# Loading experts 2 and 3 of x straight into fp16 by a casting DMA, in place of an fp32 load and a ScalarE cast

A Trainium2 kernel in Tile, reviewed for correctness before it was run.

## The reference

~~~python
import numpy as np
def setup_inputs():
    n_experts, capacity, hidden, expert_hidden = 8, 256, 512, 2048
    return {
        "x": np.random.randn(n_experts, capacity, hidden).astype(np.float32),
        "w1": np.random.randn(n_experts, hidden, expert_hidden).astype(np.float32),
        "w2": np.random.randn(n_experts, expert_hidden, hidden).astype(np.float32),
        "b1": np.random.randn(n_experts, expert_hidden).astype(np.float32),
        "b2": np.random.randn(n_experts, hidden).astype(np.float32),
    }
def reference(x: np.ndarray, w1: np.ndarray, w2: np.ndarray,
              b1: np.ndarray, b2: np.ndarray) -> np.ndarray:
    h = np.matmul(x, w1) + b1[:, np.newaxis, :]
    h = np.maximum(h, 0)
    return (np.matmul(h, w2) + b2[:, np.newaxis, :]).astype(np.float32)
import numpy as _np_drawn
_drawn = setup_inputs
def setup_inputs():
    _np_drawn.random.seed(5911908)
    return _drawn()
~~~

## The kernel before

This version passed the check below.

~~~python
from contextlib import ExitStack
import concourse.bass as bass
import concourse.tile as tile
from concourse import bass_utils, mybir
from concourse._compat import with_exitstack
@with_exitstack
def kernel_body(
    ctx: ExitStack,
    tc: tile.TileContext,
    x: bass.AP,
    w1: bass.AP,
    w2: bass.AP,
    b1: bass.AP,
    b2: bass.AP,
    out: bass.AP,
):
    nc = tc.nc
    fp32 = mybir.dt.float32
    fp16 = mybir.dt.float16
    relu_of = mybir.ActivationFunctionType.Relu
    E, T, H = x.shape
    M = w1.shape[2]
    P = 128
    nTB = T // P
    nKC = H // P
    nJ = M // P
    B = 32
    nB = P // B
    LAG = 3
    NW = 3
    NX = 4
    NH = LAG + 1
    NPH = 4
    GROUPS = {0: 4, 4: 2}
    GROUP_OF = {f + i: (f, n) for f, n in GROUPS.items() for i in range(n)}
    FIRST = {0: 1, 1: 1, 2: 2, 4: 4}
    X_OF = {f + i: (f, n, i) for f, n in FIRST.items() for i in range(n)}
    CUT = {E - 2: nJ // 2, E - 1: 11 * nJ // 16}
    nQ = 2
    QJ = nJ // nQ
    ENDS = nTB * nQ
    def sb(name, shape, dt=fp16):
        return nc.alloc_sbuf_tensor(name, shape, dt).ap()
    w1_f = sb("w1sb", [P, NW * nKC * M + nJ])
    w1_sb = w1_f[:, 0 : NW * nKC * M].rearrange("p (n kc m) -> p n kc m", n=NW, kc=nKC)
    w2_sb = sb("w2sb", [P, NW, nJ, H])
    hT = sb("hTsb", [P, NH, nJ, T])
    xT = sb("xTsb", [P, NX, nKC, T])
    x16 = {f: sb(f"x16_{f}", [P, n * nTB, H]) for f, n in FIRST.items()}
    grouped = {f: sb(f"outg{f}", [P, n * nTB, H], fp32) for f, n in GROUPS.items()}
    pair = [sb(f"pair{i}", [P, nTB, H], fp32) for i in range(2)]
    b2_sb = sb("b2sb", [1, E * H])
    b1_rows = sb("b1rows", [E * nB, M // nB], fp32)
    b1T = sb("b1T", [P, nJ * B + nB - 1], fp32)
    ident = sb("ident", [P, P])
    ones1 = sb("ones1", [1, P])
    steps = hT[:, NH - 1, 0 : B * B // T, :].rearrange("p a (n c) -> p (a n) c", c=B)
    steps_turned = hT[:, NH - 1, B * B // T : 2 * B * B // T, :].rearrange(
        "p a (n c) -> p (a n) c", c=B)
    ph = [nc.alloc_psum_tensor(f"ph{i}", [P, 512], fp32).ap() for i in range(NPH)]
    po = nc.alloc_psum_tensor("po", [P, 2, nTB, 512], fp32).ap()
    def sem(name):
        return nc.alloc_semaphore(name)
    s_x = sem("s_x")
    s_w1 = [sem(f"s_w1_{i}") for i in range(NW)]
    s_w2 = {(e, h): sem(f"s_w2_{e}_{h}") for e in range(E) for h in range(2 if e in CUT else 1)}
    s_out = {e: sem(f"s_out{e}") for e in (0, 4, E - 2)}
    memsets = sem("memsets")
    turned_steps = sem("turned_steps")
    made_ident = sem("made_ident")
    halves = sem("halves")
    pt_full = sem("pt_full")
    b1T_full = sem("b1T_full")
    cast = sem("cast")
    xT_full = sem("xT_full")
    w1_in = sem("w1_in")
    w2_in = sem("w2_in")
    ph_full = sem("ph_full")
    ph_free = sem("ph_free")
    po_full = sem("po_full")
    po_free_a = sem("po_free_a")
    po_free_d = sem("po_free_d")
    def rows_of(e):
        return P // GROUP_OF[e][1] if e in GROUP_OF else P
    def x_rows(e):
        return FIRST[X_OF[e][0]] * nTB
    def relu(e, j):
        rows = rows_of(e)
        R = x_rows(e)
        to, columns = hT[:, e % NH, j, :], ph[j % NPH][:, 0:T]
        if T // rows > R:
            m = T // rows // R
            to = to.rearrange("p (m r i) -> p m r i", m=m, r=R)
            columns = columns.rearrange("p (r i m) -> p m r i", r=R, m=m)
        else:
            m = R // (T // rows)
            to = to.rearrange("p (r i m) -> p r i m", m=m, i=rows // m)
            columns = columns.rearrange("p (m r i) -> p r i m", m=m, i=rows // m)
        at = j * B + e * nB + nB - 1
        return nc.scalar.activation(
            out=to, in_=columns, func=relu_of, bias=b1T[:, at : at + 1], scale=1.0)
    def result(e):
        if e in GROUP_OF:
            first, n = GROUP_OF[e]
            return grouped[first], (e - first) * (P // n), P // n, n
        return pair[e - (E - 2)], 0, P, 1
    def evict(e, lo, hi, k, copy):
        t, at, rows, split = result(e)
        return copy(
            out=t.rearrange("p (tb s) h -> p tb s h", s=split)[at : at + rows, lo:hi, k, :],
            in_=po[k * rows : (k + 1) * rows, e % 2, lo:hi, 0:H])
    def scalar_from(e):
        return 0 if e in GROUP_OF else nTB // 2
    def out_of(first, n):
        return out[first : first + n].rearrange("e (p r) h -> (e p) r h", r=n * nTB)
    x32 = {e: pair[e] for e in range(2)}
    x32[2] = grouped[0][:, 0 : FIRST[2] * nTB, :]
    def w1_of(e):
        return w1[e].rearrange("(p kc) m -> p kc m", kc=nKC)
    def x_of(first):
        n = FIRST[first]
        return x[first : first + n].rearrange("e (p r) h -> (e p) r h", r=n * nTB)
    def run_sync():
        s = nc.sync
        for step in range(E + LAG):
            if step < E:
                s.wait_ge(s_w1[step % NW], 16 * (step // NW + 1 + (step % NW == 1)))
                s.sem_inc(w1_in, 1)
            if step >= LAG:
                e = step - LAG
                for h in range(2):
                    if (e, h) in s_w2:
                        s.wait_ge(s_w2[e, h], 16)
                    s.sem_inc(w2_in, nQ // 2)
                    if e == E - 1 and h == 0:
                        s.wait_ge(po_free_a, E)
                        s.wait_ge(po_free_d, E)
                        s.dma_start(out=out_of(E - 2, 1), in_=pair[0]).then_inc(s_out[E - 2], 16)
    def run_gpsimd():
        g = nc.gpsimd
        def load_w1(e):
            if e >= NW:
                g.wait_ge(ph_full, nJ * (e - NW + 1))
            g.dma_start(out=w1_sb[:, e % NW], in_=w1_of(e)).then_inc(s_w1[e % NW], 16)
        def load_w2(e):
            if e >= NW:
                g.wait_ge(po_full, ENDS * (e - NW + 1))
            src = w2[e].rearrange("(p j) h -> p j h", j=nJ)
            cuts = (0, CUT[e], nJ) if e in CUT else (0, nJ)
            for h, (lo, hi) in enumerate(zip(cuts, cuts[1:])):
                g.dma_start(
                    out=w2_sb[:, e % NW, lo:hi], in_=src[:, lo:hi]).then_inc(s_w2[e, h], 16)
        load_w1(0)
        g.dma_start(
            out=b2_sb, in_=b2.rearrange("e h -> (e h)").rearrange("(o f) -> o f", o=1),
        ).then_inc(s_w1[1], 16)
        g.memset(steps, 0.0).then_inc(memsets, 1)
        g.memset(ident, 0.0).then_inc(memsets, 1)
        g.memset(ones1, 1.0).then_inc(memsets, 1)
        g.wait_ge(memsets, 1)
        g.memset(steps.rearrange("p n c -> p (n c)")[:, :: B + 1], 1.0).then_inc(memsets, 1)
        for step in range(1, E + LAG):
            if step < E:
                if step == 4:
                    g.dma_start(out=x16[step], in_=x_of(step)).then_inc(s_x, 16)
                load_w1(step)
            if step == NW - 1:
                tc.wait_critical_data_deps()
            if step >= LAG:
                load_w2(step - LAG)
        g.wait_ge(s_w2[E - 1, 0], 16)
        for first in sorted(GROUPS, reverse=True):
            done = 1 + first + GROUPS[first]
            g.wait_ge(po_free_a, done)
            g.dma_start(out=out_of(first, GROUPS[first]), in_=grouped[first]).then_inc(
                s_out[first], 16)
    def run_scalar():
        a = nc.scalar
        for e in range(2):
            a.copy(out=x16[e], in_=x32[e]).then_inc(halves, 1)
        a.wait_ge(turned_steps, 1)
        marks = {0: (ph_free, NPH), 1: (po_free_a, 1), nB - 1: (made_ident, 1)}
        for b in range(nB):
            part = slice(b * B, (b + 1) * B)
            ins = a.copy(out=ident[part, part], in_=steps_turned[part, :, 0])
            if b in marks:
                ins.then_inc(*marks[b])
        for e in range(2):
            a.wait_ge(pt_full, e + 1)
            a.copy(
                out=xT[:, e],
                in_=ph[2 + e].bitcast(fp16).rearrange("p (kc t) -> p kc t", kc=nKC),
            ).then_inc(xT_full, 1)
        a.copy(out=x16[2], in_=x32[2]).then_inc(cast, 1)
        a.wait_ge(b1T_full, 1)
        for step in range(E + LAG):
            if step < E:
                for j in range(nJ):
                    a.wait_ge(ph_full, nJ * step + j + 1)
                    relu(step, j).then_inc(ph_free, 1)
            if step >= LAG:
                e = step - LAG
                a.wait_ge(po_full, ENDS * (e + 1))
                for k in range(result(e)[3]):
                    ins = evict(e, scalar_from(e), nTB, k, a.copy)
                ins.then_inc(po_free_a, 1)
    def run_vector():
        v = nc.vector
        v.wait_ge(memsets, 4)
        v.transpose(out=steps_turned, in_=steps).then_inc(turned_steps, 1)
        for b in range(nB):
            ins = v.transpose(
                out=b1T[b * B : (b + 1) * B, nB - 1 - b : nB - 1 - b + nJ * B],
                in_=b1_rows.rearrange("r (i j) -> r j i", j=nJ))
            if b == 0:
                ins.then_inc(po_free_d, 1 + len(GROUP_OF))
        ins.then_inc(b1T_full, 1)
        def turn(e):
            first, n, at = X_OF[e]
            R, wide = n * nTB, P // n
            if at == 0:
                v.wait_ge(*((cast, 1) if first == 2 else (s_x, 16)))
            if e >= NX:
                v.wait_ge(ph_full, nJ * (e - NX + 1))
            to = xT[:, e % NX].rearrange("p kc (r i) -> p kc r i", r=R)
            for half in range(wide // B):
                p0 = at * wide + half * B
                for b in range(nB):
                    src = x16[first][p0 : p0 + B, :, b * (H // nB) : (b + 1) * (H // nB)]
                    ins = v.transpose(
                        out=to[b * B : (b + 1) * B, :, :, half * B : (half + 1) * B],
                        in_=src.rearrange("p r (i kc) -> p kc r i", kc=nKC))
            ins.then_inc(xT_full, 1)
        turn(2)
        turn(3)
        for e in range(E):
            if e + NX < E:
                turn(e + NX)
            if scalar_from(e):
                v.wait_ge(po_full, ENDS * (e + 1) - 1)
                for k in range(result(e)[3]):
                    ins = evict(e, 0, scalar_from(e), k, v.tensor_copy)
                ins.then_inc(po_free_d, 1)
    def run_tensor():
        t = nc.tensor
        t.wait_ge(made_ident, 1)
        for e in range(2):
            t.wait_ge(halves, e + 1)
            pt = ph[2 + e].bitcast(fp16).rearrange("p (kc r i) -> p kc r i", kc=nKC, r=nTB)
            for r in range(nTB):
                rows = x16[e][:, r, :].rearrange("p (i kc) -> p kc i", kc=nKC)
                for kc in range(nKC):
                    ins = t.transpose(out=pt[:, kc, r, :], in_=rows[:, kc, :], identity=ident)
            ins.then_inc(pt_full, 1)
        t.wait_ge(xT_full, 2)
        mult, mod, least = (getattr(mybir.AluOpType, n) for n in ("mult", "python_mod", "min"))
        xT_f = xT.rearrange("p n kc t -> p (n kc t)")
        w2_f = w2_sb.rearrange("p n j h -> p (n j h)")
        hT_f = hT.rearrange("p n j t -> p (n j t)")
        po_f = po.rearrange("p n tb h -> p (n tb h)")
        names = ("due", "w1_at", "x_at", "due2", "w2_at", "h_at", "o_at", "b_at", "next_e", "all_h", "next_s")
        due, w1_at, x_at, due2, w2_at, h_at, o_at, b_at, next_e, all_h, next_s = (
            t.alloc_register(n) for n in names)
        t.reg_mov(x_at, 0)
        for r in (w1_at, due2, w2_at, h_at, o_at, b_at, next_e):
            t.reg_add(r, x_at, 0)
        t.reg_add(due, x_at, 2)
        t.reg_add(next_s, x_at, 1)
        def val(r, top, low=0):
            return t.snap(r, min_val=low, max_val=top)
        def turn_over(r, by, size):
            t.reg_add(r, r, by)
            t.reg_alu(r, r, size, mod)
        def ahead(*aps, weights=False):
            t.keepalive_nop([t.lower_ap(ap, for_matmul_weights=weights) for ap in aps])
        def w1_cols(at, i, kc):
            return w1_f[:, bass.ds(at + (kc * M + i), M)].rearrange(
                "p (q j) -> p q j", j=nJ)[:, :, 0]
        with t.Fori(0, E + LAG) as s:
            with t.If(s < E):
                turn = val(next_s, E, 1)
                t.wait_ge(w1_in, turn)
                t.wait_ge(xT_full, turn)
                t.reg_add(next_s, next_s, 1)
                x_e = val(x_at, (NX - 1) * nKC * T)
                x_cols = [xT_f[:, bass.ds(x_e + kc * T, T)] for kc in range(nKC)]
                ahead(*x_cols[0:2])
                ahead(*x_cols[2:4])
                with t.Fori(0, nJ // NPH):
                    w1_j = val(w1_at, (NW - 1) * nKC * M + nJ - NPH)
                    for i in range(NPH):
                        if i % 2 == 0:
                            t.wait_ge(ph_free, val(due, E * nJ, 1))
                        for kc in range(nKC):
                            if kc % 2 == 0:
                                ahead(w1_cols(w1_j, i, kc), w1_cols(w1_j, i, kc + 1), weights=True)
                            if i % 2 == 1 and kc == nKC - 1:
                                t.reg_add(due, due, 2)
                            ins = t.matmul(
                                out=ph[i][:, 0:T],
                                lhsT=w1_cols(w1_j, i, kc),
                                rhs=x_cols[kc],
                                start=(kc == 0),
                                stop=(kc == nKC - 1),
                            )
                        ins.then_inc(ph_full, 1)
                    t.reg_add(w1_at, w1_at, NPH)
                turn_over(w1_at, nKC * M - nJ, NW * nKC * M)
                turn_over(x_at, nKC * T, NX * nKC * T)
            with t.If(s >= LAG):
                o = val(o_at, nTB * 512)
                b_e = val(b_at, (E - 1) * H)
                for tb in range(nTB):
                    t.matmul(
                        out=po_f[:, bass.ds(o + tb * 512, H)],
                        lhsT=ones1,
                        rhs=b2_sb[0:1, bass.ds(b_e, H)],
                        start=True,
                        stop=False,
                        skip_group_check=True,
                    )
                with t.Fori(0, nQ):
                    t.reg_add(due2, due2, 1)
                    t.wait_ge(w2_in, val(due2, nQ * E, 1))
                    w_e = val(w2_at, (NW * nJ - QJ) * H)
                    h_e = val(h_at, (NH * nJ - QJ) * T)
                    for tb in range(nTB):
                        for j in range(QJ):
                            ins = t.matmul(
                                out=po_f[:, bass.ds(o + tb * 512, H)],
                                lhsT=hT_f[:, bass.ds(h_e + (j * T + tb * P), P)],
                                rhs=w2_f[:, bass.ds(w_e + j * H, H)],
                                start=False,
                                stop=(j == QJ - 1),
                                skip_group_check=True,
                            )
                        ins.then_inc(po_full, 1)
                    turn_over(w2_at, QJ * H, NW * nJ * H)
                    turn_over(h_at, QJ * T, NH * nJ * T)
                turn_over(o_at, nTB * 512, 2 * nTB * 512)
                t.reg_add(b_at, b_at, H)
                t.reg_add(next_e, next_e, 1)
                t.reg_alu(all_h, next_e, nJ, mult)
                t.reg_add(all_h, all_h, nJ + NPH)
                t.reg_alu(all_h, all_h, E * nJ + NPH, least)
                done, turned = val(next_e, E, 1), val(all_h, E * nJ + NPH, 1)
                t.wait_ge(po_free_a, done)
                t.wait_ge(po_free_d, done)
                t.wait_ge(ph_free, turned)
    def first_loads():
        for to, rows in (
            (x32[0], x_of(0)),
            (x32[1], x_of(1)),
            (b1_rows, b1.rearrange("e (b i) -> (e b) i", b=nB)),
            (x32[2], x_of(2)),
        ):
            tc.keep_in_program_order(nc.sync.dma_start(out=to, in_=rows))
    first_loads()
    with tc.tile_critical(sync_engine=mybir.EngineType.Pool, no_gpsimd_drain=True):
        run_gpsimd()
        run_sync()
        run_scalar()
        run_vector()
        run_tensor()
        nc.sync.wait_ge(po_free_a, 1 + E)
        nc.sync.wait_ge(po_free_d, 1 + E)
    last = tc.keep_in_program_order(nc.sync.dma_start(out=out_of(E - 1, 1), in_=pair[1]))
    with tc.issue_after(last.ins):
        landed = nc.sync.alloc_register("landed")
        nc.sync.reg_mov(landed, 16)
        whole = nc.sync.snap(landed, min_val=1, max_val=16)
        for done in s_out.values():
            nc.sync.wait_ge(done, whole)
        nc.sync.sem_inc(w1_in, 1)
_INS = ['x', 'w1', 'w2', 'b1', 'b2']
_OUTS = [((8, 256, 512), 'float32')]
def kernel(**inputs):
    import numpy as _np
    import concourse.bacc as _bacc
    import concourse.tile as _tile
    from concourse import mybir as _mybir
    from concourse.bass_utils import run_bass_kernel_spmd as _run
    nc = _bacc.Bacc("TRN2", target_bir_lowering=False, num_devices=1)
    arrays, args = {}, []
    for name in _INS:
        a = _np.ascontiguousarray(inputs[name])
        if a.dtype.kind in "iu":
            a = a.astype(_np.int64)
        arrays[f"in_{name}_dram"] = a
        args.append(nc.dram_tensor(f"in_{name}_dram", a.shape, _mybir.dt.from_np(a.dtype), kind="ExternalInput").ap())
    for i, (shape, dtype) in enumerate(_OUTS):
        dt = _mybir.dt.from_np(_np.dtype(dtype))
        args.append(nc.dram_tensor(f"out_{i}_dram", shape, dt, kind="ExternalOutput").ap())
    with _tile.TileContext(nc) as tc:
        kernel_body(tc, *args)
    r = _run(nc, [arrays], core_ids=[0])
    got = tuple(r.results[0][f"out_{i}_dram"] for i in range(len(_OUTS)))
    return got[0]
~~~

## The change

The input of experts 2 and 3 used to arrive in fp32 in the `grouped[0]` buffer through the sync queue, and ScalarE then cast it into `x16[2]`. The new version lets the gpsimd queue load it directly into `x16[2]` with a cast during the DMA, as was already done for experts 4 to 7. ScalarE loses one large copy before its first relu, and the `cast` semaphore goes away. VectorE now waits on `s_x` for both loads, at 16 for the first and 32 for the second.

~~~diff
--- before.py
+++ after.py
@@ -70,9 +70,8 @@
     made_ident = sem("made_ident")
     halves = sem("halves")
     pt_full = sem("pt_full")
     b1T_full = sem("b1T_full")
-    cast = sem("cast")
     xT_full = sem("xT_full")
     w1_in = sem("w1_in")
     w2_in = sem("w2_in")
     ph_full = sem("ph_full")
@@ -160,9 +159,9 @@
         g.wait_ge(memsets, 1)
         g.memset(steps.rearrange("p n c -> p (n c)")[:, :: B + 1], 1.0).then_inc(memsets, 1)
         for step in range(1, E + LAG):
             if step < E:
-                if step == 4:
+                if step in FIRST and step > 1:
                     g.dma_start(out=x16[step], in_=x_of(step)).then_inc(s_x, 16)
                 load_w1(step)
             if step == NW - 1:
                 tc.wait_critical_data_deps()
@@ -190,9 +189,8 @@
             a.copy(
                 out=xT[:, e],
                 in_=ph[2 + e].bitcast(fp16).rearrange("p (kc t) -> p kc t", kc=nKC),
             ).then_inc(xT_full, 1)
-        a.copy(out=x16[2], in_=x32[2]).then_inc(cast, 1)
         a.wait_ge(b1T_full, 1)
         for step in range(E + LAG):
             if step < E:
                 for j in range(nJ):
@@ -218,9 +216,9 @@
         def turn(e):
             first, n, at = X_OF[e]
             R, wide = n * nTB, P // n
             if at == 0:
-                v.wait_ge(*((cast, 1) if first == 2 else (s_x, 16)))
+                v.wait_ge(s_x, 16 if first == 2 else 32)
             if e >= NX:
                 v.wait_ge(ph_full, nJ * (e - NX + 1))
             to = xT[:, e % NX].rearrange("p kc (r i) -> p kc r i", r=R)
             for half in range(wide // B):
@@ -351,9 +349,8 @@
         for to, rows in (
             (x32[0], x_of(0)),
             (x32[1], x_of(1)),
             (b1_rows, b1.rearrange("e (b i) -> (e b) i", b=nB)),
-            (x32[2], x_of(2)),
         ):
             tc.keep_in_program_order(nc.sync.dma_start(out=to, in_=rows))
     first_loads()
     with tc.tile_critical(sync_engine=mybir.EngineType.Pool, no_gpsimd_drain=True):
~~~

## The check

The check is the build for the chip, then a run in the instruction-level simulator with its race detector on. The run must end, and the outputs must be finite and agree with the reference within bounds. The ways it can end:

A. it passes
B. a data race: two accesses to the same memory (SBUF, PSUM or DRAM) that nothing orders, a PSUM bank conflict among them
C. a semaphore race: a wait that different increments can meet, or an increment or clear that is not ordered with a wait and can change what the wait sees
D. deadlock or hang: instructions wait on each other for ever, whether the build finds the cycle, the simulator stops, or the run times out
E. NaN or inf turns up in an output or on the way
F. wrong values: finite, but they differ from the reference by more than the check allows
G. a read of memory that was never written or still holds another tile's data, or an access out of bounds
H. the build refuses the kernel: no space, an operand or instruction that the hardware rules do not allow, or a check of the builder such as low-precision accumulation
I. the chip stops the program with an error

## The review, before the run

**Shapes and dtypes.** `x_of(2)` is `[128, 4, 512]` and `x16[2]` is `[P, 2 * nTB, H]`, the same. Casting needs the gpsimd queue, and the load is issued there, just as `x16[4]` was. No build problem is visible.

**Buffers.** `grouped[0]` no longer receives input, so its only writers are the evictions. `x16[2]` has one writer, the DMA, and one reader, `turn(2)` and `turn(3)`. `x32[2]` is now an unused view.

**Deadlock.** The step-2 DMA is issued behind only `g.wait_ge(memsets, 1)`. The step-4 DMA stands behind `ph_full >= 16` from `load_w1(3)`, which needs only expert 0. `turn(4)` waits for 32 and two DMAs give 32. The totals match and no cycle appears.

**`xT_full`, the place that deserves the least trust.** It has two incrementing engines. ScalarE adds one after each copy into `xT[:, 0]` and `xT[:, 1]`. VectorE adds one at the end of each `turn(e)` for e = 2 to 7. TensorE waits with `t.wait_ge(xT_full, 2)` and takes that to mean that ScalarE's two copies are done.

In the old version this held. `turn(2)` waited on `(cast, 1)`, and ScalarE incremented `cast` after both `xT_full` copies in its own program order. The removed copy therefore also ordered ScalarE's two increments before VectorE's first one.

Now `turn(2)` waits only for `v.wait_ge(s_x, 16 if first == 2 else 32)`.
- VectorE's path is `memsets >= 4`, the transpose of `steps`, four transposes into `b1T`, then `s_x`.
- The gpsimd path to `s_x` is `load_w1(0)`, the b2 load, the memsets, `load_w1(1)` and the x DMA.
- - Neither path waits for ScalarE's `xT` copies, which themselves wait for TensorE's `pt_full`.

So `turn(2)` and `turn(3)` may legally supply the count of 2, or one of them may join one ScalarE copy. TensorE would then read `xT` slots 0 and 1 unwritten. It could also write `ph[2]` and `ph[3]` while ScalarE still reads transposes there, because `ph_free` got its 4 credits at the first `ident` copy. The 4 MiB w1 loads ahead of the x DMA make ScalarE likely to win in time, but timing is not an ordering.

**`s_x`.** Two DMAs now share it, with a wait between their counts. The second is issued after `ph_full >= 16`. Expert 0 needs `w1_in >= 1`, ScalarE's copies and relus, and `b1T_full`. VectorE increments `b1T_full` before it reaches the `s_x` wait, so nothing in expert 0 needs `turn(2)` or the first x DMA.

Both DMAs can thus be in flight together. The Trainium skill's DMA page says that each of 16 engines posts its own +1, and that a later DMA's early increments can fill an earlier wait. `s_x >= 16` could pass with part of `x16[2]` missing.

By contrast, `s_w1[0]` is reused safely: `load_w1(3)` waits on `ph_full`, which depends on `w1_in`, which sync raises only after its wait on `s_w1[0]`. `s_w1[1]` has two loads in flight at first, but its first wait is for the full 32.

**Other semaphores.** Each of `ph_free`, `po_free_a`, `po_free_d`, `w1_in` and `w2_in` has a single incrementing engine in program order, unchanged. `halves`, `pt_full` and `b1T_full` are also unchanged.

**Numerics.** The fp32 to fp16 cast moves from ScalarE to the DMA, as experts 4 to 7 already have it, so values should stay within bounds if the usual order happens.

Two waits can be met by the wrong increments, and a race detector should report that even when the simulated timing is kind.

Chances: A 7%, B 4%, C 85%, D 1%, E 0.5%, F 0.5%, G 1%, H 1%, I 0%.

Forecast: C

## The result

The version failed with a semaphore race.

~~~text
SemaphoreRace: DVE (I-459) increments semaphore 123:xT_full from 2 to 3 and is not ordered after PE (I-513)'s wait for it >= 2, which can be met by Activation (I-155) (incremented it to 1), Activation (I-157) (incremented it to 2) and also by Activation (I-155) (incremented it to 1) and this update: on hardware the wait may pass after either.
~~~

## The repair

A later version passed the same check. Against the failing version:

~~~diff
--- before.py
+++ after.py
@@ -61,7 +61,7 @@
     po = nc.alloc_psum_tensor("po", [P, 2, nTB, 512], fp32).ap()
     def sem(name):
         return nc.alloc_semaphore(name)
-    s_x = sem("s_x")
+    s_x = {first: sem(f"s_x{first}") for first in FIRST if first > 1}
     s_w1 = [sem(f"s_w1_{i}") for i in range(NW)]
     s_w2 = {(e, h): sem(f"s_w2_{e}_{h}") for e in range(E) for h in range(2 if e in CUT else 1)}
     s_out = {e: sem(f"s_out{e}") for e in (0, 4, E - 2)}
@@ -113,7 +113,6 @@
     def out_of(first, n):
         return out[first : first + n].rearrange("e (p r) h -> (e p) r h", r=n * nTB)
     x32 = {e: pair[e] for e in range(2)}
-    x32[2] = grouped[0][:, 0 : FIRST[2] * nTB, :]
     def w1_of(e):
         return w1[e].rearrange("(p kc) m -> p kc m", kc=nKC)
     def x_of(first):
@@ -160,8 +159,8 @@
         g.memset(steps.rearrange("p n c -> p (n c)")[:, :: B + 1], 1.0).then_inc(memsets, 1)
         for step in range(1, E + LAG):
             if step < E:
-                if step in FIRST and step > 1:
-                    g.dma_start(out=x16[step], in_=x_of(step)).then_inc(s_x, 16)
+                if step in s_x:
+                    g.dma_start(out=x16[step], in_=x_of(step)).then_inc(s_x[step], 16)
                 load_w1(step)
             if step == NW - 1:
                 tc.wait_critical_data_deps()
@@ -217,7 +216,7 @@
             first, n, at = X_OF[e]
             R, wide = n * nTB, P // n
             if at == 0:
-                v.wait_ge(s_x, 16 if first == 2 else 32)
+                v.wait_ge(s_x[first], 16)
             if e >= NX:
                 v.wait_ge(ph_full, nJ * (e - NX + 1))
             to = xT[:, e % NX].rearrange("p kc (r i) -> p kc r i", r=R)
@@ -229,6 +228,7 @@
                         out=to[b * B : (b + 1) * B, :, :, half * B : (half + 1) * B],
                         in_=src.rearrange("p r (i kc) -> p kc r i", kc=nKC))
             ins.then_inc(xT_full, 1)
+        v.wait_ge(xT_full, 2)
         turn(2)
         turn(3)
         for e in range(E):
~~~

## Which parts matter

Each of these was run through the same check:

- only the part of the repair at lines 116 to 116 (from `x32[2] = grouped[0][:, 0 : FIRST[2] * nTB, :]`) of the failing version: failed with a semaphore race, as before
- only the part of the repair at lines 232 to 232 (from `turn(2)`) of the failing version: failed with a semaphore race ("SemaphoreRace: Pool (I-74) increments semaphore 100:s_x from 16 to 32 and is not ordered after DVE (I-453)'s wait for it >= 16, which can be met by Pool (I-68) (incremented it to 16) and also by this update: on hardware the wait may pass after either.")
- the repair without its part at lines 116 to 116 (from `x32[2] = grouped[0][:, 0 : FIRST[2] * nTB, :]`) of the failing version: passed the check
- the repair without its part at lines 232 to 232 (from `turn(2)`) of the failing version: failed with a semaphore race, as before

## Why

The change removed a semaphore that was also an ordering edge.

`xT_full` is incremented by two engines. ScalarE increments it once after each of its two copies into `xT[:, e]`. VectorE increments it at the end of each `turn(e)`, for experts 2 to 7. Before its loop, TensorE runs `t.wait_ge(xT_full, 2)`, which is meant to cover ScalarE's two copies.

In the old version, the deleted line `a.copy(out=x16[2], in_=x32[2]).then_inc(cast, 1)` stood after both copies in ScalarE's program order, and `turn(2)` waited for `cast`. VectorE's first increment therefore came after both of ScalarE's, and only those two could bring the count to 2.

In the failing version `turn(2)` waits on `s_x` alone. The path to it runs through the gpsimd queue's memsets and loads, and nothing on it waits for ScalarE's copies into `xT`. The message states the outcome: PE's wait for `>= 2` can be met by Activation's increments I-155 and I-157, or by I-155 and DVE's I-459. In the simulated run DVE came last, taking the count "from 2 to 3", so the checker objects to a missing order and not to an order that occurred.

There was a second fault behind the first. Both x loads on the gpsimd queue increment `s_x`, and VectorE waits for 16 on it before it later waits for 32. The second load is issued after `load_w1(3)`, which waits for `ph_full >= nJ`, which is 16. Expert 0 supplies those 16, and nothing in expert 0 needs VectorE's wait on `s_x`: `b1T_full` is incremented earlier in VectorE's order, and `xT[:, 0]` comes from ScalarE. The second load's increments are thus not ordered after the wait for 16.

The repair removes each fault separately.

- `v.wait_ge(xT_full, 2)` before `turn(2)` holds VectorE until the count is 2. VectorE has not yet incremented at that point, so both increments must be ScalarE's. This restores the order that `cast` gave, and it is a cure.
- The three places that make `s_x` a dictionary, increment `s_x[step]` and wait on `s_x[first]` give each load its own semaphore. Each wait for 16 can then be met by one DMA only. This is also a cure.

The runs decide that both are needed. With the VectorE wait alone, the check failed on `s_x`, "from 16 to 32". Without that wait, the rest of the repair failed with a semaphore race as before. Without the removal of `x32[2]`, the repair passed. That line defined a view nothing reads any more, so its removal is cleanup.

The evidence does not show whether the wrong order would have occurred in a real run, or how much time the added wait costs. Other cures, such as a separate semaphore for ScalarE's two copies, were not run.

## On a chip

The fault is real by the code: if VectorE's increment arrives early, TensorE can go on before ScalarE has copied out both transposes. It can then overwrite `ph[3]` while ScalarE still needs it or, if VectorE's first two increments both come early, read `xT` slot 0 unfilled, and the results would be wrong. The tool says that "on hardware the wait may pass after either". For the shared `s_x`, the Trainium skill's DMA page reports stale data observed on trn2 when two in-flight DMAs share a semaphore. How often either would happen with this kernel's timing is not shown.

## The review in hindsight

The review was right in letter and cause. The deciding step was to ask what the deleted copy had ordered besides its own data: "The removed copy therefore also ordered ScalarE's two increments before VectorE's first one." It then traced both paths to the new wait and found that neither passes through ScalarE's copies. The tool's first message names that semaphore, that wait and that pair of engines.

It also found the second fault, in `s_x`, by showing that expert 0's `ph_full` counts do not depend on VectorE's wait. The run with only the VectorE wait added confirmed it. It put `xT_full` first as the place of least trust, and that was the semaphore reported first. Its remark that `ph[2]` and `ph[3]` could be overwritten while ScalarE still reads them follows from the code but was not run. It went too far in saying that slot 1 of `xT` would be read unwritten: after its first four groups TensorE waits for `ph_free` counts above 4, which come from relus, and those follow both copies in ScalarE's program order.

## What to carry to other kernels

When a change deletes a semaphore or an instruction that increments one, list everything that came earlier in that engine's program order: the wait on it may have ordered that too, though for a compute instruction such as this copy not the completion of DMAs that the engine had merely issued. For any semaphore that several engines increment, check that at each wait only the intended increments can make up the count. Give each DMA that may be in flight its own semaphore when a wait falls between their counts. Fixing the first reported race can expose another, so trace every wait that the change touched, and every wait on a semaphore whose increments the deleted edge had ordered.
